# A change to a kernel

A Trainium2 kernel in raw Bass. Each change is traced through the code before it is run; then its result is given, and at the end why.

## The inputs

From the reference program:

~~~python
D_MODEL = 1024
BATCH = 1
SEQ = 512
DEPTH = 2
DEC_BATCH = 1
DEC_SEQ = 32
PAST_LEN = 128
CHUNK = 64
Q_BLOCK = 128
N_A_LAYERS = DEPTH // 2
N_B_LAYERS = DEPTH - N_A_LAYERS
SB_HEAD_DIM = 64
SB_HEADS = D_MODEL // SB_HEAD_DIM
SB_WIDTH = SB_HEADS * SB_HEAD_DIM
MLA_NOPE = 128
MLA_ROPE = 64
MLA_V = 128
MLA_QK = MLA_NOPE + MLA_ROPE
MLA_HEADS = D_MODEL // MLA_V
MLA_WIDTH = MLA_HEADS * MLA_V
KV_LORA = D_MODEL // 2
Q_LORA = D_MODEL // 2
ROPE_THETA = 10000.0
EPS = 1e-6
NEG_BIG = -1e30
kernel_name = "sb_mla_yoco_stream_step"
_drawn_inputs = setup_inputs
def setup_inputs(seed: int = 0) -> dict:
    key = jax.random.key(seed)
    ks = iter(jax.random.split(key, 32))
    def nrm(shape, scale=1.0):
        return jax.random.normal(next(ks), shape, jnp.float32) * scale
    def gain(shape):
        return 1.0 + 0.1 * nrm(shape)
    d = D_MODEL
    return {
        "x_prompt": nrm((BATCH, SEQ, d)),
        "x_sample": nrm((DEC_BATCH, DEC_SEQ, d)),
        "cache_sb_k": nrm((N_A_LAYERS, DEC_BATCH, PAST_LEN, SB_HEADS, SB_HEAD_DIM)),
        "cache_sb_v": nrm((N_A_LAYERS, DEC_BATCH, PAST_LEN, SB_HEADS, SB_HEAD_DIM)),
        "cache_mla_latent": nrm((DEC_BATCH, PAST_LEN, KV_LORA)),
        "cache_mla_kpe": nrm((DEC_BATCH, PAST_LEN, MLA_ROPE)),
        "g_pre_a": gain((N_A_LAYERS, d)),
        "w_in_a": nrm((N_A_LAYERS, d, 4 * SB_WIDTH), d ** -0.5),
        "g_q_a": gain((N_A_LAYERS, SB_HEAD_DIM)),
        "g_k_a": gain((N_A_LAYERS, SB_HEAD_DIM)),
        "w_o_a": nrm((N_A_LAYERS, SB_WIDTH, d), SB_WIDTH ** -0.5),
        "g_kv": gain((d,)),
        "w_kv_a": nrm((d, KV_LORA + MLA_ROPE), d ** -0.5),
        "g_kv_a": gain((KV_LORA,)),
        "g_kpe": gain((MLA_ROPE,)),
        "w_kv_b": nrm((KV_LORA, MLA_HEADS * (MLA_NOPE + MLA_V)), KV_LORA ** -0.5),
        "g_knope": gain((MLA_NOPE,)),
        "g_pre_b": gain((N_B_LAYERS, d)),
        "w_in_b": nrm((N_B_LAYERS, d, Q_LORA + MLA_WIDTH), d ** -0.5),
        "g_qa": gain((N_B_LAYERS, Q_LORA)),
        "w_q_b": nrm((N_B_LAYERS, Q_LORA, MLA_HEADS * MLA_QK), Q_LORA ** -0.5),
        "g_qn": gain((N_B_LAYERS, MLA_NOPE)),
        "g_qp": gain((N_B_LAYERS, MLA_ROPE)),
        "w_o_b": nrm((N_B_LAYERS, MLA_WIDTH, d), MLA_WIDTH ** -0.5),
        "g_final": gain((d,)),
    }
def setup_inputs(seed=0):
    import zlib
    import numpy as np
    out = dict(_drawn_inputs(seed))
    spreads = {}
    factors = {'g_q_a': 3.416, 'g_knope': 8.0, 'g_pre_b': 5.516, 'g_qa': 8.0, 'g_qn': 8.0, 'g_qp': 8.0}
    for name, (base, spread) in spreads.items():
        noise = np.random.default_rng([zlib.crc32(name.encode()), seed]).standard_normal(out[name].shape)
        drawn = base * np.exp(spread * noise) if base else spread * noise
        out[name] = __import__('jax').numpy.asarray(drawn.astype(out[name].dtype))
    for name, factor in factors.items():
        out[name] = (out[name] * factor).astype(out[name].dtype)
    return out
~~~

## The kernel

This version passes the check below. Parts that the changes do not touch are left out, as marked.

~~~python
from contextlib import ExitStack
import numpy as np
import concourse.bass as bass
from concourse import mybir
F32 = mybir.dt.float32
F32R = mybir.dt.float32r
BF16 = mybir.dt.bfloat16
ALU = mybir.AluOpType
ACT = mybir.ActivationFunctionType
AX = mybir.AxisListType
P = 128
D = 1024
KD = D // P
SEQ, SMP, PAST = 512, 32, 128
NT = SEQ // P
TT = NT + 1
TOK = SEQ + SMP
HALF = TOK // 2
FLAT = KD * TOK + P - SMP
HD = 64
NP = D // P
# ... lines 22 to 25 left out
MP = NH // 2
# ... lines 27 to 34 left out
EPS = 1e-6
BIG = -1e30
G_OA, G_LAT, G_KPE, G_QA, G_GATE, G_D, G_OB = NP, NP + 2, NP + 3, NP + 4, NP + 5, NP + 7, NP + 7 + MP
LA = 320
LB = KV + ROPE - LA
PIECES = 4
COLS = {g: KD * 512 for g in range(G_OB + 2)}
COLS[G_LAT], COLS[G_KPE] = KD * LA, KD * LB
for _g in range(G_D, G_OB):
    COLS[_g] = KL * WD
UA = 1 + 2 * NT
UNIT_A = [None] + [(h, i) for i in reversed(range(NT)) for h in range(2)]
OA = 1 + NT
# ... lines 48 to 56 left out
DVE_A = [("C", 0), ("N", 0), ("C", 1), ("S", 0), ("N", 1), ("D", 0), ("O", 0), ("C", 2), ("W", 0), ("D", 1), ("C", 3),
         ("N", 2), ("M", 0), ("N", 3), ("O", 1), ("D", 2), ("D", 3), ("O", 2), ("G", 0), ("O", 3), ("W", 1), ("V", 0),
         ("W", 2), ("W", 3), ("G", 1), ("O", 4), ("H", 0)]
START_A = [("C", 0), ("N", 0), ("C", 1), ("N", 1), ("W", 0), ("X", 0), ("C", 2), ("N", 2), ("W", 1), ("X", 1), ("C", 3),
           ("N", 3), ("W", 2), ("M", 0), ("X", 2), ("G", 0), ("X", 3), ("W", 3), ("V", 0), ("X", 4), ("G", 1), ("Z", 0)]
# ... lines 62 to 74 stand in the diff
CD = len(CHUNKS)
CHUNK_D = {s: n for n, s in enumerate(CHUNKS)}
TURN = {"B": "Z", "Q": "X", "K": "Y"}
# ... lines 78 to 134 left out
def build(nc, a, out, scratch):
    x_p = a["x_prompt"][0].rearrange("(t p) d -> p t d", p=P)
    x_s = a["x_sample"][0]
# ... lines 138 to 151 left out
    with ExitStack() as ctx:
        base = (nc.sbuf_base + 63) // 64 * 64
# ... lines 154 to 165 left out
        def alias(name, shape, off, dt=F32):
            return place(name, shape, dt, off)
        ident = keep("ident", [P, P])
# ... lines 169 to 183 left out
        neg_half = keep("neg_half", [P, 4])
# ... lines 185 to 195 left out
        row_ss = keep("row_ss", [P, 3, TT])
        row_ms = keep("row_ms", [P, 3, TT])
        row_r = keep("row_r", [P, 3, TT])
        end_ms = keep("end_ms", [P, 8])
        half_ms, smp_ss, smp_ms, smp_r = end_ms[:, 0:NT], end_ms[:, 4:5], end_ms[:, 5:6], end_ms[:, 6:7]
# ... lines 201 to 203 left out
        raw = keep("raw", [P, KD * 512])
# ... lines 205 to 207 left out
        ht = [keep(f"ht{s}", [P, FLAT], F32R) for s in ("hi", "lo")]
# ... lines 209 to 214 stand in the diff
        vtok, o = alias("vtok", [P, 2, NT, P], o)
# ... lines 216 to 224 left out
        sgate, o = alias("sgate", [P, 2, TOK], o)
# ... lines 226 to 236 left out
        gated, o = alias("gated", [P, TOK], o)
        sq_s, o = alias("sq_s", [P, P], o)
        x2, o = alias("x2", [P, TT, D], o_s)
        xn, o = alias("xn", [P, TT, D], o)
        dump, _ = alias("dump", [P, D], o)
# ... lines 242 to 285 left out
        same = alias("same", [P, P], top - 512)[0]
        ys = alias("ys", [P, 2, P], top - 1536)[0]
        g_ys = alias("g_ys", [P, 2, P], top - 2560)[0]
        assert o_prob <= top - 2560
        bank = [ctx.enter_context(nc.psum_tensor(f"bank{b}", [P, 512], F32)) for b in range(8)]
        XTB = [(bank[4], bank[5]), (bank[2], bank[3])]
        LAB, QAB = [bank[2], bank[0], bank[1]], [bank[1], bank[0]]
        PRJ, SCR, TRB, OUT, XB = bank[0:2], bank[2:4], bank[4:6], bank[6], bank[7]
        def sem(name):
            return ctx.enter_context(nc.semaphore(name))
        s_hi = sem("s_hi")
        s_lo = sem("s_lo")
        s_raw = [sem(f"s_raw{j}") for j in range(PIECES)]
# ... lines 299 to 309 left out
        s_glo = sem("s_glo")
        s_x2d = [sem(f"s_x2d{i}") for i in range(TT)]
        s_rows_g = sem("s_rows_g")
        s_x2sum = sem("s_x2sum")
        s_x2out = sem("s_x2out")
        s_ct = sem("s_ct")
        s_latc = sem("s_latc")
        s_latn = sem("s_latn")
# ... lines 318 to 332 left out
        s_stay = sem("s_stay")
# ... lines 334 to 337 left out
        s_odone = sem("s_odone")
        s_gcol = sem("s_gcol")
        s_xn = sem("s_xn")
# ... lines 341 to 351 left out
        s_ghi = sem("s_ghi")
        s_zeros_b = sem("s_zeros_b")
        s_yprod = sem("s_yprod")
        s_ct_lo = sem("s_ct_lo")
        s_ct_hi = sem("s_ct_hi")
# ... lines 357 to 362 stand in the diff
        s_lata = sem("s_lata")
# ... lines 364 to 381 left out
        s_row_ss = sem("s_row_ss")
# ... lines 383 to 393 left out
        s_same = sem("s_same")
        s_ys_d = sem("s_ys_d")
# ... lines 396 to 404 left out
        s_row_ms = sem("s_row_ms")
        s_row_r = sem("s_row_r")
# ... lines 407 to 418 left out
        def raw_count(g):
            return 32 * (g + 1)
# ... lines 421 to 423 left out
        def acol(t, k, tile, width=TOK):
            return t[:, k * width + tile * P:k * width + tile * P + P]
        def row_tiles(g, j, slot, cols):
            m, n = gain_row(g)
# ... lines 428 to 433 stand in the diff
            return qn2[:, sl, 2 * NOPE:QR].rearrange("p (h s d) -> p h s d", h=2, s=2)[:, :, s, :]
        def three(eng, dst, pairs, ready=None):
            n = len(pairs)
            for k, (st, mv) in enumerate(pairs):
# ... lines 438 to 445 left out
        def _(sp):
            def load_group(g, piece, js=range(PIECES)):
                for j in js:
                    if not isinstance(g, int) or g:
                        known = isinstance(g, int)
                        split = j + 1
                        if known:
                            split = max(split, min(PIECES, -(-(j + 1) * COLS[g] // COLS[g - 1])))
                        sp.wait_ge(s_hi, PIECES * (g - 1) + split)
# ... lines 455 to 460 stand in the diff
                v = raw[:, :].rearrange("p (k f c) -> p k f c", k=KD, f=4)
                load_group(g, lambda j: [(v[:, k, :, :], w_in[:, k, :, bass.ds(g * P, P)])
                                         for k in (2 * j, 2 * j + 1)], js)
            def load_cols(g, w, c0, n, js=range(PIECES)):
# ... lines 465 to 553 left out
            sp.wait_ge(s_glo, NP)
            sp.wait_ge(s_kout, 16 * NP)
# ... lines 556 to 562 stand in the diff
                             (sin_t[:, :, :], a["rope_sin"].rearrange("(t p) d -> p t d", p=P))]:
                sp.dma_start(dst, src).then_inc(s_rope_d, 16)
            sp.dma_start(g_lat[:, :], a["g_kv_a"].rearrange("(a n) -> a n", a=1).to_broadcast([P, KV])).then_inc(s_rows_g, 16)
# ... lines 566 to 577 stand in the diff
            load_late(G_QA)
            for i, t in enumerate(ORDER):
                n = P if t < NT else SMP
                sp.wait_ge(s_latn, i + 1)
# ... lines 582 to 589 left out
            sp.dma_start(g_fin[:, :], a["g_final"].rearrange("(a n) -> a n", a=1).to_broadcast([P, D])).then_inc(s_gfin, 16)
            g_by_group = a["g_final"].rearrange("(a h j c) -> a h j c", a=1, h=2, j=4)
# ... lines 592 to 599 stand in the diff
            sp.wait_ge(s_latout, 32 * TT)
            for t in range(NT):
                sp.dma_start(x2e[:, t, :], scratch[t * P:(t + 1) * P, :]).then_inc(s_x2in[t], 16)
            y_by_group = y_s[0].rearrange("t (h j c) -> t h j c", h=2, j=4)
            sp.wait_ge(s_ys_n, 1)
            for j in range(4):
                sp.dma_start(y_by_group[:, :, j, :], ys[j * SMP:(j + 1) * SMP, :, :]).then_inc(s_yout, 16)
# ... lines 607 to 613 left out
        def _(pe):
            def weights(g):
                pe.wait_ge(s_hi, PIECES * (g + 1))
                pe.wait_ge(s_lo, PIECES * (g + 1))
            def piece(g, kn=KD):
                def ready(k):
                    if k * PIECES % kn == 0:
                        pe.wait_ge(s_hi, PIECES * g + k * PIECES // kn + 1)
                        pe.wait_ge(s_lo, PIECES * g + k * PIECES // kn + 1)
                return ready
            def sample_k(k):
                for j in range(3):
                    mm = pe.matmul(XB[j * SMP:(j + 1) * SMP, 0:P], hs[:, k, :],
                                   raw[:, k * 512 + j * P:k * 512 + (j + 1) * P], start=(k == 0), stop=(k == KD - 1),
                                   skip_group_check=True)
# ... lines 629 to 713 left out
            def out_a(p, par, o):
# ... lines 715 to 730 left out
                for j in range(i + 1):
                    for h in range(2):
                        r = slice(h * HD, (h + 1) * HD)
                        mm = pe.matmul(OUT[r, i * P:(i + 1) * P], vtok[:, par, j, r], wt[:, i % 2, j, h, :],
# ... lines 735 to 758 stand in the diff
                            proj_a(q, qpar, n)
                            if not att and n + 3 < NT:
                                turn_x(n + 3)
                        elif what == "M" and not (isinstance(q, int) and q + 1 >= NP):
# ... lines 763 to 778 left out
            def turn_x(t):
# ... lines 780 to 782 left out
                for j in range(2):
                    if begun(2 * (i - 2) + j + 1):
                        pe.wait_ge(s_xt_lo, 2 * (i - 2) + j + 1)
                    for k in range(KD // 2):
                        K = j * KD // 2 + k
# ... lines 788 to 806 left out
            pe.wait_ge(s_dve_c, CA * NP)
            pe.wait_ge(s_xev, XA * NP)
            step_a(7, 1, ahead=False)
            def residual(n, ks=range(KD)):
                for k in ks:
                    mm = residual_k(n, k)
# ... lines 813 to 850 stand in the diff
                    ([acol(ht[m], k, ORDER[i]) for m in range(2)], [wcol(G_LAT, m, k, 0, LA, LA) for m in range(2)])
                    for k in range(KD)], piece(G_LAT) if i == 0 else None).then_inc(s_lata, 1)
            def lat_b(i):
                if begun(i - 1):
                    pe.wait_ge(s_latn, i - 1)
                if i == 1:
                    pe.wait_ge(s_ct_lo, 2 * (TT - 1))
# ... lines 858 to 860 left out
            def lat_turn(i):
# ... lines 862 to 868 left out
                if i < TT:
                    pe.wait_ge(s_latn, i + 1)
# ... lines 871 to 873 left out
                for k in range(KL):
# ... lines 875 to 883 stand in the diff
            lat_b(2)
            pe.wait_ge(s_ct_lo, 2 * TT)
# ... lines 886 to 1107 left out
            for t in range(NT):
# ... lines 1109 to 1111 left out
                mm.then_inc(s_yprod, 1)
                if t == 0:
                    pe.wait_ge(s_same, 8)
                    pe.wait_ge(s_ys_ss, 1)
                    pe.matmul(XB[:, 2 * P:2 * P + 1], same[:, :], smp_ss[:, :], start=True,
                              stop=True).then_inc(s_ys_fold, 1)
        def last_reader(g):
# ... lines 1119 to 1125 stand in the diff
                return s_latm, TT
            if g == G_GATE + 1:
                return s_latm, 2 * TT
            return s_proj, CA * NP + NH * (g - G_D + 1)
        def last_reader_d(h):
            if isinstance(h, int) and h < 0:
# ... lines 1132 to 1138 stand in the diff
            return t[:, j * KD // 2 * TOK:(j + 1) * KD // 2 * TOK].rearrange(
# ... lines 1140 to 1145 stand in the diff
                n = cols // PIECES
                act.wait_ge(s_raw[j], raw_count(g))
                if gain_row(g):
                    for hi, _, w, scale in row_tiles(g, j, slot, cols):
                        last = nc.scalar.activation(hi, w, ACT.Copy, scale=scale)
                    last.then_inc(s_hi, 1)
                    return
                c = slice(j * n, (j + 1) * n)
                nc.scalar.activation(whi[slot][:, c], raw[:, c], ACT.Copy).then_inc(s_hi, 1)
            def split_group(g):
                if g > 1:
                    sem, n = last_reader(g)
                    act.wait_ge(sem, n)
                for j in range(PIECES):
                    split_piece(g, j, g % 2, COLS[g])
            def square_x(t):
# ... lines 1162 to 1165 left out
                nc.scalar.activation(dump_x[0:n, :], x_in[0:n, t, :], ACT.Square,
                                     accum_out=row_ss[0:n, 0, t:t + 1]).then_inc(s_row_ss, 1)
# ... lines 1168 to 1236 left out
            def stay_a(p, par, u):
# ... lines 1238 to 1242 left out
                nc.scalar.activation(stay[0:r, ub, SEQ - n:SEQ], SCR[ub][0:r, 0:n], ACT.Sigmoid,
                                     scale=-1.0).then_inc(s_stay, 1)
            def wtev_a(p, par, u):
                ub = (par + u) % 2
                act.wait_ge(s_tr, UA * p + u + 1)
                if u == 0:
                    if begun(OA * (p - 1) + 1):
                        act.wait_ge(s_av, OA * (p - 1) + 1)
                    nc.scalar.activation(wts[:, :, :],
                                         TRB[ub][:, 0:2 * P].rearrange("p (j c) -> p j c", j=2)[:, :, 0:2 * SMP],
                                         ACT.Copy).then_inc(s_wtev, 1)
# ... lines 1254 to 1259 left out
                nc.scalar.activation(wt[:, i % 2, 0:i + 1, h, :],
                                     TRB[ub][:, 0:(i + 1) * P].rearrange("p (j c) -> p j c", j=i + 1),
# ... lines 1262 to 1268 stand in the diff
                        q, qpar = p + 1, 1 - par
# ... lines 1270 to 1304 left out
            step_a(6, 0)
# ... lines 1306 to 1342 stand in the diff
                if t != NT:
                    nc.scalar.activation(turned(latt[0], lat_slot(t), P), bank[4][:, :].rearrange("p (k c) -> p k c", k=KL),
                                         ACT.Copy).then_inc(s_lat_hi, 1)
# ... lines 1346 to 1349 left out
                nc.scalar.activation(dst, bank[5][:, 0:n], ACT.Copy).then_inc(s_kpet_e, 1)
            def qa_hi(t):
                n = P
                act.wait_ge(s_latx, LT + t + 1)
                nc.scalar.activation(turned(qat[0], t, n, width=SEQ),
                                     bank[4][:, :].rearrange("p (k c) -> p k c", k=KL)[:, :, 0:n],
                                     ACT.Copy).then_inc(s_lat_hi, 1)
# ... lines 1357 to 1361 left out
            def square_b(i):
                act.wait_ge(s_latm, i + 1)
                b = bank[3 + 3 * (i % 2)]
# ... lines 1365 to 1371 stand in the diff
            lat_hi(0)
            square_a(3)
            split_late(G_QA, 0)
# ... lines 1375 to 1384 left out
            for t in range(TT):
                act.wait_ge(s_latm, TT + t + 1)
                act.wait_ge(s_lat_ss, TT + t)
                nc.scalar.activation(sqc[:, :], QAB[t % 2][:, :], ACT.Square,
                                     accum_out=lat_ss[:, TT + t, 0:1]).then_inc(s_lat_ss, 1)
# ... lines 1390 to 1531 left out
        def _(pool):
            def split_piece(g, j, slot, cols):
                n = cols // PIECES
                c = slice(j * n, (j + 1) * n)
                pool.wait_ge(s_hi, PIECES * g + j + 1)
                nc.gpsimd.tensor_tensor(wlo[slot][:, c], raw[:, c], whi[slot][:, c].bitcast(F32),
                                        ALU.subtract).then_inc(s_lo, 1)
            def split_group(g):
                if g > 1:
                    sem, n = last_reader(g)
                    pool.wait_ge(sem, n)
                for j in range(PIECES):
                    split_piece(g, j, g % 2, COLS[g])
# ... lines 1545 to 1573 left out
            nc.gpsimd.affine_select(out=seen[:, SEQ - P:SEQ], in_=seen[:, SEQ - P:SEQ], compare_op=ALU.is_gt, fill=1.0,
                                    base=0, pattern=[[-1, P]], channel_multiplier=1).then_inc(s_masks, 1)
            for h in range(2):
                r = slice(h * SMP, (h + 1) * SMP)
                pool.wait_ge(s_masks, 4 + h)
                nc.gpsimd.affine_select(out=seen_s[r, PAST:SKEY], in_=seen_s[r, PAST:SKEY], compare_op=ALU.is_gt,
                                        fill=1.0, base=0, pattern=[[-1, SMP]],
                                        channel_multiplier=1).then_inc(s_masks, 1)
# ... lines 1582 to 1590 left out
            def sample_r(g):
                r = slice(0, 2 * SMP)
                pool.wait_ge(s_smp_ms, g + 1)
                nc.gpsimd.tensor_tensor(rstd_s[r, :], msq_s[r, :], neg_half[r, 0:2], ALU.pow).then_inc(s_smp_r, 1)
            def step_a(p, par, att=True, ahead=True):
                for what, n in DVE_A if att else START_A:
# ... lines 1597 to 1600 left out
                    elif what == "M" and ahead and not (isinstance(p, int) and p + 2 >= NP):
                        sample_r(p + 2)
# ... lines 1603 to 1617 stand in the diff
                if n < TT:
                    nc.gpsimd.tensor_tensor(lat_ss[:, n, 0:1], lat_ss[:, n, 0:1], lat_ss[:, n, 2:3],
                                            ALU.add).then_inc(s_lat_sum, 1)
                    pool.wait_ge(s_lat_sum, n + 1)
                nc.gpsimd.tensor_scalar(lat_ms[:, n, 0:1], lat_ss[:, n, 0:1], 1.0 / KV, EPS,
                                        ALU.mult, ALU.add).then_inc(s_lat_ms, 1)
# ... lines 1624 to 1649 left out
            def rope_lo(q, t):
                pool.wait_ge(s_qhi, NT * q + t + 1)
                nc.gpsimd.tensor_tensor(rope_part(t % 2, 1), pe_tmp2[:, 0, :].rearrange("p (h d) -> p h d", h=2),
                                        rope_part(t % 2, 0), ALU.subtract).then_inc(s_qlo, 1)
# ... lines 1654 to 1658 left out
                        rope_lo(p + 1, CHUNKS[n][1])
# ... lines 1660 to 1671 stand in the diff
                                        ALU.add).then_inc(s_half_ms, 1)
            def second_half(t):
                pool.wait_ge(s_half_ss, NT + t + 1)
                pool.wait_ge(s_half_ms, NT + t)
                nc.gpsimd.tensor_scalar(row_ms[:, 2, t:t + 1], row_ss[:, 2, t:t + 1], 1.0 / D, half_ms[:, t:t + 1],
                                        ALU.mult, ALU.add).then_inc(s_half_ms, 1)
                pool.wait_ge(s_half_ms, NT + t + 1)
                nc.gpsimd.tensor_tensor(row_r[:, 2, t:t + 1], row_ms[:, 2, t:t + 1], neg_half[:, 0:1],
                                        ALU.pow).then_inc(s_row_r, 1)
# ... lines 1681 to 1688 left out
        def _(dve):
# ... lines 1690 to 1707 left out
            def split_piece(g, j, slot, cols):
                n = cols // PIECES
                c = slice(j * n, (j + 1) * n)
                dve.wait_ge(s_hi, PIECES * g + j + 1)
                if gain_row(g):
                    for hi, lo, w, scale in row_tiles(g, j, slot, cols):
                        last = v.scalar_tensor_tensor(out=lo, in0=w, scalar=scale, in1=hi.bitcast(F32), op0=ALU.mult,
                                                      op1=ALU.subtract)
                    last.then_inc(s_lo, 1)
                    return
                v.tensor_tensor(wlo[slot][:, c], raw[:, c], whi[slot][:, c].bitcast(F32),
                                ALU.subtract).then_inc(s_lo, 1)
            def split_late(g, j):
                if j == 0:
                    sem, n = last_reader(g)
                    dve.wait_ge(sem, n)
                split_piece(g, j, g % 2, COLS[g])
# ... lines 1725 to 1741 left out
            v.tensor_scalar(g_s[0:SMP, :, :], g_s[0:SMP, :, :], HD ** -0.5, None, ALU.mult).then_inc(s_gscale, 1)
# ... lines 1743 to 1749 stand in the diff
                dve.wait_ge(s_sqd, NT * q + c + 1)
                if begun(NT * q + c - 1):
                    dve.wait_ge(s_rs, NT * q + c - 1)
                v.tensor_reduce(ssq[:, sl, :], sq[:, :].rearrange("p (a d) -> p a d", a=4), AX.X,
                                ALU.add).then_inc(s_msq_d, 1)
                dve.wait_ge(s_msq_d, NT * q + c + 1)
                v.tensor_scalar(msq[:, sl, :], ssq[:, sl, :], 1.0 / HD, EPS, ALU.mult, ALU.add).then_inc(s_mean, 1)
# ... lines 1757 to 1796 left out
            def weight_a(p, par, u):
# ... lines 1798 to 1804 left out
                dve.wait_ge(s_left, UA * p + u + 1)
                if begun(UA * p + u - 1):
                    dve.wait_ge(s_tr, UA * p + u - 1)
                v.tensor_tensor(wgt[0:r, ub, 0:n], left[0:r, ub, SEQ - n + 1:SEQ + 1], left[0:r, ub, SEQ - n:SEQ],
                                ALU.subtract).then_inc(s_wgt, 1)
            def gate_out(p, par, o):
                dve.wait_ge(s_av, OA * p + o + 1)
                if o == 0:
                    if begun(p):
# ... lines 1814 to 1823 stand in the diff
                        if not att and n + 3 < NT:
# ... lines 1825 to 1857 left out
                step_a(2 * i + 2, 0)
# ... lines 1859 to 1887 stand in the diff
            def rotary_norm(src, r, gain):
# ... lines 1889 to 1917 left out
            def qa_lo(t):
# ... lines 1919 to 1925 left out
                v.tensor_tensor(turned(qat[1], t, n, width=SEQ),
                                bank[4][:, :].rearrange("p (k c) -> p k c", k=KL)[:, :, 0:n],
# ... lines 1928 to 1934 stand in the diff
                dve.wait_ge(s_lat_r, i + 1)
# ... lines 1936 to 1938 left out
                v.scalar_tensor_tensor(out=lat[:, t, LA:KV], in0=b[:, 0:KV - LA], scalar=lat_r[:, i, 0:1],
                                       in1=g_lat[:, LA:KV], op0=ALU.mult, op1=ALU.mult).then_inc(s_latn, 1)
# ... lines 1941 to 2128 left out
            dve.wait_ge(s_lo, PIECES * (G_D + 1))
# ... lines 2130 to 2132 left out
            gated_lo(KD - 1)
            for j in range(1, PIECES):
                split_piece(G_OB + 1, j, (G_OB + 1) % 2, COLS[G_OB + 1])
            def add_y(t, nh):
                c = slice(nh * 512, (nh + 1) * 512)
                dve.wait_ge(s_yprod, 2 * TT + NT * nh + t + 1)
                v.tensor_tensor(x2e[:, t, c], bank[t][:, :], x2e[:, t, c], ALU.add).then_inc(s_ysum, 1)
            def norm_y(t):
                dve.wait_ge(s_row_r, 2 * TT + t + 1)
                for nh in range(2):
                    c = slice(nh * 512, (nh + 1) * 512)
                    v.scalar_tensor_tensor(out=x2e[:, t, c], in0=x2e[:, t, c], scalar=row_r[:, 2, t:t + 1],
                                           in1=g_fin[:, c], op0=ALU.mult, op1=ALU.mult).then_inc(s_yn, 1)
            def add_sample(nh):
# ... lines 2147 to 2153 stand in the diff
                add_y(t, 0)
# ... lines 2155 to 2157 left out
            v.tensor_scalar(smp_ms[:, :], XB[:, 2 * P:2 * P + 1], 1.0 / D, EPS, ALU.mult, ALU.add).then_inc(s_ys_ms, 1)
# ... lines 2159 to 2172 left out
def kernel(**inputs):
# ... lines 2174 to 2181 left out
    scratch = nc.dram_tensor("x2_scratch", (TT * P, D), F32, kind="Internal").ap()
# ... lines 2183 to 2185 left out
~~~

## The check

Each version is built for the chip and then run in the instruction-level simulator with its race detector on. The run must end, and the outputs must be finite and agree with the reference within bounds. A version can fail by a data race, a semaphore race, a deadlock, NaN or inf, wrong values, a read of memory that it has not written, or a refusal by the build. The simulator fills memory that was never written with NaN and refuses most reads of bytes that still belong to an earlier tile.

## Change 1, to the kernel above

~~~diff
--- before.py
+++ after.py
@@ -62,13 +62,13 @@
 PE_Z = [("S", 0), ("D", 0), ("R", 0), ("D", 1), ("T", 0), ("R", 1), ("T", 1), ("O", 0), ("R", 2), ("T", 2), ("D", 2),
         ("R", 3), ("O", 1), ("T", 3), ("R", 4), ("T", 4), ("D", 3), ("R", 5), ("O", 2), ("T", 5), ("R", 6), ("T", 6),
         ("R", 7), ("O", 3), ("R", 8), ("T", 7), ("R", 9), ("T", 8), ("R", 10), ("O", 4)]
-PE_Z += [("R", r) for r in range(11, 3 * (KD - 1))]
+PE_Z += [("J", 0)] + [("R", r) for r in range(11, 3 * (KD - 1))]
 ACT_Z = [("S", 0), ("D", 0), ("T", 0), ("D", 1), ("T", 1), ("T", 2), ("D", 2), ("T", 3), ("T", 4), ("D", 3), ("T", 5),
-         ("T", 6), ("T", 7), ("T", 8), ("H", 0), ("W", 0), ("W", 1), ("W", 2), ("W", 3)]
+         ("T", 6), ("T", 7), ("T", 8), ("H", 0), ("W", 0), ("W", 1)]
 DVE_Z = [("S", 0), ("D", 0), ("D", 1), ("O", 0), ("D", 2), ("O", 1), ("D", 3), ("O", 2), ("O", 3), ("O", 4), ("H", 0),
-         ("W", 0), ("W", 1), ("W", 2), ("W", 3)]
-RES_BANK = [3, 0, 1, 7, 2, 3, 0, 2, 0, 1]
-RES_FREE = {TT: 1, TT + 1: 2, TT + 2: 5, TT + 3: 7, TT + 4: 3}
+         ("W", 0), ("W", 1)]
+RES_BANK = [0, 1, 7, 3, 0, 1, 3, 1]
+RES_FREE = {NT: 1, NT + 1: 2, NT + 2: 4, NT + 3: 6}
 ORDER = [NT] + list(range(NT))
 UNIT_D = [None] + [(h, i) for h in range(2) for i in reversed(range(NT))]
 CHUNKS = [("B", NT)] + [(w, t) for t in range(NT) for w in "QK"] + [("K", TT)]
@@ -209,6 +209,7 @@
         o_gt = at[0]
         gt = [keep(f"gt{s}", [P, FLAT], F32R) for s in ("hi", "lo")]
         o_s = at[0]
+        gt_f = alias("gt_f", [P, KD * TOK], o_gt)[0]
         x_in, _ = alias("x_in", [P, TT, D], o_gt)
         qkt, o = alias("qkt", [P, 2, 2, SEQ], o_s)
         qs, o = alias("qs", [P, 2, 2 * SMP], o)
@@ -357,6 +358,9 @@
         s_lat_lo = sem("s_lat_lo")
         s_kpet_e = sem("s_kpet_e")
         s_krl = sem("s_krl")
+        s_res_smp = sem("s_res_smp")
+        s_x2smp = sem("s_x2smp")
+        s_x2fold = sem("s_x2fold")
         s_qhi = sem("s_qhi")
         s_qlo = sem("s_qlo")
         s_latx = sem("s_latx")
@@ -428,6 +432,9 @@
             for K in range(j * KD // PIECES, (j + 1) * KD // PIECES):
                 c = slice(K * n, (K + 1) * n)
                 yield whi[slot][:, c], wlo[slot][:, c], raw[:, c], g_col[:, m, K:K + 1]
+        def sample_gated(k):
+            c = k * TOK + SEQ
+            return gt_f[:, bass.ds(c, SMP)]
         def lat_slot(t):
             return min(t, NT)
         def rope_part(sl, s):
@@ -455,6 +462,8 @@
                         sp.wait_ge(s_lo, PIECES * (g - 1) + split)
                         if not known or g <= NP:
                             sp.wait_ge(s_smp, PIECES * (g - 1) + split)
+                        if known and G_OA < g <= G_LAT:
+                            sp.wait_ge(s_res_smp, g - G_OA)
                     for dst, src in piece(j):
                         sp.dma_start(dst, src).then_inc(s_raw[j], 16)
             def load_pair(g, js=range(PIECES)):
@@ -556,7 +565,9 @@
             for i in range(2):
                 sp.wait_ge(s_vout[i], 8 * NP)
                 sp.wait_ge(s_sout[i], 16 * NP)
-            sp.dma_start(x2[0:SMP, NT, :], x_s).then_inc(s_x2d[NT], 16)
+            x_by_group = x_s.rearrange("t (h j c) -> t h j c", h=2, j=4)
+            for j in range(4):
+                sp.dma_start(ys[j * SMP:(j + 1) * SMP, :, :], x_by_group[:, :, j, :]).then_inc(s_x2d[NT], 16)
             for t in range(NT):
                 sp.dma_start(x2[:, t, :], x_p[:, t, :]).then_inc(s_x2d[t], 16)
             for dst, src in [(cos_t[:, :, :], a["rope_cos"].rearrange("(t p) d -> p t d", p=P)),
@@ -566,12 +577,11 @@
             sp.dma_start(g_qar[:, :], a["g_qa"].to_broadcast([P, KV])).then_inc(s_rows_g, 16)
             load_late(G_LAT)
             load_late(G_KPE)
-            for i, t in enumerate(ORDER):
-                n = P if t < NT else SMP
-                sp.wait_ge(s_x2sum, TT + i + 1)
-                sp.dma_start(scratch[t * P:t * P + n, :], x2[0:n, t, :]).then_inc(s_x2out, 16)
+            for t in range(NT):
+                sp.wait_ge(s_x2sum, NT + t + 1)
+                sp.dma_start(scratch[t * P:(t + 1) * P, :], x2[:, t, :]).then_inc(s_x2out, 16)
             sp.wait_ge(s_ct, 2 * TT)
-            sp.wait_ge(s_x2out, 16 * TT)
+            sp.wait_ge(s_x2out, 16 * NT)
             sp.dma_start(lat[:, TT, :], a["cache_mla_latent"][0]).then_inc(s_latc, 16)
             for h in range(2):
                 sp.dma_start(kpe[:, TT, h * ROPE:(h + 1) * ROPE], a["cache_mla_kpe"][0]).then_inc(s_latc, 16)
@@ -592,8 +602,6 @@
             for j in range(4):
                 r = slice(j * SMP, (j + 1) * SMP)
                 sp.dma_start(g_ys[r, :, :], g_by_group[:, :, j, :].to_broadcast([SMP, 2, P])).then_inc(s_ys_d, 16)
-                sp.dma_start(ys[r, :, :], scratch[SEQ:TOK, :].rearrange("t (h j c) -> t h j c", h=2, j=4)[:, :, j, :]
-                             ).then_inc(s_ys_d, 16)
             sp.wait_ge(s_ys_prod, 1)
             load_late(G_OB + 1)
             sp.wait_ge(s_score2, UA * MP)
@@ -735,24 +743,38 @@
                                        start=(j == 0), stop=(j == i))
                 mm.then_inc(s_av, 1)
             def residual_k(n, k):
-                i, nh = n % TT, n // TT
-                st = [acol(gt[m], k, ORDER[i]) for m in range(2)]
+                t, nh = n % NT, n // NT
+                st = [acol(gt[m], k, t) for m in range(2)]
                 mv = [wcol(G_OA + nh, m, k, 0, 512, 512) for m in range(2)]
                 b = bank[RES_BANK[n]][:, :]
                 pe.matmul(b, st[0], mv[0], start=(k == 0), stop=False)
                 pe.matmul(b, st[0], mv[1], start=False, stop=False)
                 return pe.matmul(b, st[1], mv[0], start=False, stop=(k == KD - 1))
             def early_k(r):
-                n, k = 1 + r // (KD - 1), r % (KD - 1)
-                if n == 1:
+                n, k = r // (KD - 1), r % (KD - 1)
+                if n == 0:
                     piece(G_OA)(k)
                     pe.wait_ge(s_ghi, k + 1)
                     pe.wait_ge(s_glo, k + 1)
                 residual_k(n, k)
+            def residual_sample(nh):
+                if nh == 0:
+                    pe.wait_ge(s_odone, OA * (NP - 1) + 1)
+                    pe.wait_ge(s_stay, UA * NP)
+                for k in range(KD):
+                    if k % 2 == 0:
+                        pe.wait_ge(s_raw[k // 2], raw_count(G_OA + nh))
+                    for j in range(4):
+                        mm = pe.matmul(bank[2][j * SMP:(j + 1) * SMP, nh * P:(nh + 1) * P], sample_gated(k),
+                                       raw[:, k * 512 + j * P:k * 512 + (j + 1) * P], start=(k == 0), stop=(k == KD - 1),
+                                       skip_group_check=True)
+                mm.then_inc(s_res_smp, 1)
             def step_a(p, par, att=True, ahead=True):
                 for what, n in START_A if not att else PE_A if ahead else PE_Z:
                     if what == "R":
                         early_k(n)
+                    elif what == "J":
+                        residual_sample(0)
                     elif what in AHEAD:
                         q, qpar = p + 1, 1 - par
                         if what == "C":
@@ -813,38 +835,50 @@
                 mm.then_inc(s_yprod, 1)
             def turn_x2(i):
                 t = ORDER[i]
-                n = P if t < NT else SMP
                 pe.wait_ge(s_xn, TT + i + 1)
                 for j in range(2):
                     if begun(2 * (i - 2) + j + 1):
                         pe.wait_ge(s_ct_lo, 2 * (i - 2) + j + 1)
+                    b = bank[4 + 2 * (i % 2) + j]
+                    if t == NT:
+                        pe.transpose(b[:, 0:P], xn[:, NT, j * P:(j + 1) * P], ident[:, :]).then_inc(s_ct, 1)
+                        continue
                     for k in range(KD // 2):
                         K = j * KD // 2 + k
-                        mm = pe.transpose(bank[4 + 2 * (i % 2) + j][:, k * P:k * P + n],
-                                          xn[0:n, t, K * P:(K + 1) * P], ident[0:n, 0:n])
+                        mm = pe.transpose(b[:, k * P:(k + 1) * P], xn[:, t, K * P:(K + 1) * P], ident[:, :])
                     mm.then_inc(s_ct, 1)
             pe.wait_ge(s_stay, UA * NP)
             for k in range(KD - 2):
-                residual_k(0, k)
-            pe.wait_ge(s_zeros_b, 2)
+                residual_k(NT - 1, k)
             pe.wait_ge(s_ghi, NP)
             pe.wait_ge(s_glo, NP)
-            residual(0, range(KD - 2, KD))
-            for n in range(1, TT - 1):
+            for n in range(NT - 1):
                 residual(n, [KD - 1])
-            residual(TT - 1)
-            weights(G_OA + 1)
-            for i in range(TT):
-                pe.wait_ge(s_x2sum, RES_FREE[TT + i])
-                residual(TT + i)
-                if i:
-                    turn_x2(i - 1)
+            residual(NT - 1, range(KD - 2, KD))
+            residual_sample(1)
+            for t in range(NT):
+                n = NT + t
+                pe.wait_ge(s_x2sum, RES_FREE[n])
+                for k in range(KD):
+                    if t == 0:
+                        piece(G_OA + 1)(k)
+                    mm = residual_k(n, k)
+                mm.then_inc(s_yprod, 1)
+                if t == 0:
+                    pe.wait_ge(s_same, 8)
+                    pe.wait_ge(s_row_ss, TT + 1)
+                    pe.matmul(bank[2][:, 2 * P:2 * P + 1], same[:, :], smp_ss[:, :], start=True,
+                              stop=True).then_inc(s_x2fold, 1)
+                else:
+                    turn_x2(t - 1)
             def lat_a(i):
                 ready = 2 * max(2, i + 1)
                 pe.wait_ge(s_ct_hi, ready)
                 pe.wait_ge(s_ct_lo, ready)
-                if i < 3:
-                    pe.wait_ge(s_x2sum, 2 * TT - 2 + i)
+                if i == 0:
+                    pe.wait_ge(s_row_ms, TT + 1)
+                elif i < 3:
+                    pe.wait_ge(s_x2sum, NT + 1 if i == 1 else 2 * NT)
                 else:
                     pe.wait_ge(s_latn, i - 2)
                 three(pe, LAB[i % 3][:, 0:LA], [
@@ -875,9 +909,11 @@
                     pe.transpose(bank[4][:, k * P:(k + 1) * P], lat[:, t, k * P:(k + 1) * P], ident[:, :])
                 pe.transpose(bank[5][:, 0:P], kpe[:, t, :], ident[:, :]).then_inc(s_latx, 1)
             lat_a(0)
+            turn_x2(TT - 2)
             lat_a(1)
             turn_x2(TT - 1)
             lat_a(2)
+            pe.wait_ge(s_x2sum, 2 * NT)
             lat_b(0)
             lat_b(1)
             lat_a(3)
@@ -1119,7 +1155,7 @@
             if not isinstance(g, int) or g < G_LAT:
                 return s_proj, CA * (g - 1)
             if g <= G_KPE:
-                return s_yprod, TT * (1 + g - G_LAT)
+                return s_yprod, NT * (1 + g - G_LAT)
             if g == G_QA:
                 return s_lata, TT
             if g <= G_GATE:
@@ -1132,7 +1168,7 @@
                 return last_reader(G_D + 1)
             return s_proj2, CD * (h + 1)
         def gt_pair(t, p):
-            return t[:, bass.ds(p * TOK, TOK)]
+            return t[:, bass.ds(p * TOK, SEQ)]
         def turned(t, tile, n, k=KL, width=LS * P):
             return t[:, 0:k * width].rearrange("p (k c) -> p k c", k=k)[:, :, tile * P:tile * P + n]
         def half_turned(t, j, tile, n):
@@ -1140,6 +1176,10 @@
                 "p (k c) -> p k c", k=KD // 2)[:, :, tile * P:tile * P + n]
         def blocks(b, n):
             return b[:, :].rearrange("p (k c) -> p k c", k=KD // 2)[:, :, 0:n]
+        def turned_x2(i):
+            for j in range(2):
+                b = bank[4 + 2 * (i % 2) + j]
+                yield j, b[:, 0:P].rearrange("p (k c) -> p k c", k=KD // 2) if i == 0 else blocks(b, P)
         @block.scalar
         def _(act):
             def split_piece(g, j, slot, cols):
@@ -1262,7 +1302,7 @@
                                      ACT.Copy).then_inc(s_wtev, 1)
             def out_hi(p):
                 act.wait_ge(s_odone, OA * (p + 1))
-                nc.scalar.activation(gt_pair(gt[0], p), gated[:, :], ACT.Copy).then_inc(s_ghi, 1)
+                nc.scalar.activation(gt_pair(gt[0], p), gated[:, 0:SEQ], ACT.Copy).then_inc(s_ghi, 1)
             def step_a(p, par, att=True, ahead=True):
                 for what, n in START_A if not att else ACT_A if ahead else ACT_Z:
                     if what in AHEAD:
@@ -1306,37 +1346,45 @@
             step_a(7, 1, ahead=False)
             def square_x2(i):
                 t = ORDER[i]
-                n = P if t < NT else SMP
-                act.wait_ge(s_x2sum, TT + i + 1)
                 act.wait_ge(s_row_ss, TT + i)
-                nc.scalar.activation(dump[0:n, :], x2[0:n, t, :], ACT.Square,
-                                     accum_out=row_ss[0:n, 1, i:i + 1]).then_inc(s_row_ss, 1)
+                if t == NT:
+                    act.wait_ge(s_x2smp, 1)
+                    nc.scalar.activation(dump[:, 0:2 * P], ys[:, :, :].rearrange("p h c -> p (h c)"), ACT.Square,
+                                         accum_out=smp_ss[:, :]).then_inc(s_row_ss, 1)
+                    return
+                act.wait_ge(s_x2sum, NT + t + 1)
+                nc.scalar.activation(dump[:, :], x2[:, t, :], ACT.Square,
+                                     accum_out=row_ss[:, 1, i:i + 1]).then_inc(s_row_ss, 1)
             def norm_x2(i):
                 t = ORDER[i]
-                n = P if t < NT else SMP
                 act.wait_ge(s_row_r, TT + i + 1)
-                nc.scalar.activation(xn[0:n, t, :], x2[0:n, t, :], ACT.Copy,
-                                     scale=row_r[0:n, 1, i:i + 1]).then_inc(s_xn, 1)
+                if t == NT:
+                    nc.scalar.activation(xn[:, NT, 0:2 * P], ys[:, :, :].rearrange("p h c -> p (h c)"), ACT.Copy,
+                                         scale=smp_r[:, :]).then_inc(s_xn, 1)
+                    return
+                nc.scalar.activation(xn[:, t, :], x2[:, t, :], ACT.Copy, scale=row_r[:, 1, i:i + 1]).then_inc(s_xn, 1)
             def x2_hi(i):
                 t = ORDER[i]
                 n = P if t < NT else SMP
-                for j in range(2):
+                for j, b in turned_x2(i):
                     act.wait_ge(s_ct, 2 * i + j + 1)
-                    nc.scalar.activation(half_turned(ht[0], j, t, n), blocks(bank[4 + 2 * (i % 2) + j], n),
-                                         ACT.Copy).then_inc(s_ct_hi, 1)
-            split_group(G_LAT)
+                    nc.scalar.activation(half_turned(ht[0], j, t, n), b, ACT.Copy).then_inc(s_ct_hi, 1)
+            def split_late(g, j):
+                if j == 0:
+                    sem, n = last_reader(g)
+                    act.wait_ge(sem, n)
+                split_piece(g, j, g % 2, COLS[g])
+            for j in (2, 3):
+                split_piece(G_OA + 1, j, (G_OA + 1) % 2, COLS[G_OA + 1])
             for i in range(TT):
                 square_x2(i)
                 if i:
                     x2_hi(i - 1)
                 norm_x2(i)
+                if i < PIECES:
+                    split_late(G_LAT, i)
             split_group(G_KPE)
             x2_hi(TT - 1)
-            def split_late(g, j):
-                if j == 0:
-                    sem, n = last_reader(g)
-                    act.wait_ge(sem, n)
-                split_piece(g, j, g % 2, COLS[g])
             def lat_hi(i):
                 t = ORDER[i] if i < TT else TT
                 act.wait_ge(s_latx, i + 1)
@@ -1365,7 +1413,7 @@
                 nc.scalar.activation(sqc[:, LA:KV], b[:, 0:KV - LA], ACT.Square, accum_out=lat_ss[:, i, 2:3])
                 nc.scalar.activation(sq_pe[:, :], b[:, KV - LA:LB], ACT.Square,
                                      accum_out=lat_ss[:, i, 1:2]).then_inc(s_lat_ss, 1)
-            act.wait_ge(s_x2out, 16 * TT)
+            act.wait_ge(s_x2out, 16 * NT)
             for i in range(3):
                 square_a(i)
                 square_b(i)
@@ -1603,15 +1651,21 @@
             step_a(-1, 1, att=False)
             step_a(0, 0)
             pool.wait_ge(s_xt, 2 * TT)
-            nc.gpsimd.memset(gt[0][:, KD * TOK:FLAT].bitcast(F32), 0.0).then_inc(s_zeros_b, 1)
-            nc.gpsimd.memset(gt[1][:, KD * TOK:FLAT].bitcast(F32), 0.0).then_inc(s_zeros_b, 1)
             with pool.Fori(0, 2) as i:
                 step_a(2 * i + 1, 1)
                 step_a(2 * i + 2, 0)
             step_a(5, 1)
             step_a(6, 0)
             step_a(7, 1, ahead=False)
-            for i in range(TT):
+            pool.wait_ge(s_glo, NP)
+            nc.gpsimd.memset(same[:, :], 0.0).then_inc(s_same, 1)
+            for i in range(7):
+                pool.wait_ge(s_same, i + 1)
+                nc.gpsimd.affine_select(out=same[:, :], in_=same[:, :], compare_op=ALU.not_equal, fill=1.0,
+                                        base=(i - 3) * SMP, pattern=[[-1, P]], channel_multiplier=1).then_inc(s_same, 1)
+            pool.wait_ge(s_row_ms, TT + 1)
+            nc.gpsimd.tensor_tensor(smp_r[:, :], smp_ms[:, :], neg_half[:, 0:1], ALU.pow).then_inc(s_row_r, 1)
+            for i in range(1, TT):
                 rms_rows(1, i)
             def rms_lat(n):
                 pool.wait_ge(s_lat_ss, n + 1)
@@ -1660,12 +1714,6 @@
             step_d(-1, 1)
             for p in range(MP):
                 step_d(p, p % 2, ahead=p + 1 < MP)
-            pool.wait_ge(s_latn, 2 * TT)
-            nc.gpsimd.memset(same[:, :], 0.0).then_inc(s_same, 1)
-            for i in range(7):
-                pool.wait_ge(s_same, i + 1)
-                nc.gpsimd.affine_select(out=same[:, :], in_=same[:, :], compare_op=ALU.not_equal, fill=1.0,
-                                        base=(i - 3) * SMP, pattern=[[-1, P]], channel_multiplier=1).then_inc(s_same, 1)
             def first_half(t):
                 pool.wait_ge(s_half_ss, t + 1)
                 nc.gpsimd.tensor_scalar(half_ms[:, t:t + 1], row_ss[:, 1, t:t + 1], 1.0 / D, EPS, ALU.mult,
@@ -1743,7 +1791,7 @@
             dve.wait_ge(s_gscale, 4)
             def out_lo(p):
                 dve.wait_ge(s_ghi, p + 1)
-                v.tensor_tensor(gt_pair(gt[1], p), gated[:, :], gt_pair(gt[0], p).bitcast(F32),
+                v.tensor_tensor(gt_pair(gt[1], p), gated[:, 0:SEQ], gt_pair(gt[0], p).bitcast(F32),
                                 ALU.subtract).then_inc(s_glo, 1)
             def sums_a(q, par, c):
                 sl = c % 2
@@ -1814,10 +1862,12 @@
                         dve.wait_ge(s_ghi, p)
                     if begun(p):
                         dve.wait_ge(s_glo, p)
-                c0, n = (SEQ, SMP) if o == 0 else ((NT - o) * P, P)
-                b0 = 0 if o == 0 else c0
-                v.tensor_tensor(gated[:, c0:c0 + n], OUT[:, b0:b0 + n], sgate[:, par, c0:c0 + n],
-                                ALU.mult).then_inc(s_odone, 1)
+                if o == 0:
+                    v.tensor_tensor(sample_gated(p), OUT[:, 0:SMP], sgate[:, par, SEQ:TOK],
+                                    ALU.mult).then_inc(s_odone, 1)
+                    return
+                c = slice((NT - o) * P, (NT - o + 1) * P)
+                v.tensor_tensor(gated[:, c], OUT[:, c], sgate[:, par, c], ALU.mult).then_inc(s_odone, 1)
             def step_a(p, par, att=True, ahead=True):
                 for what, n in START_A if not att else DVE_A if ahead else DVE_Z:
                     if what == "C" and ahead:
@@ -1859,29 +1909,38 @@
             step_a(5, 1)
             step_a(6, 0)
             step_a(7, 1, ahead=False)
-            def add_x(i, nh):
-                t = ORDER[i]
-                n = P if t < NT else SMP
+            def add_x(t, nh):
                 c = slice(nh * 512, (nh + 1) * 512)
-                m = TT * nh + i
-                dve.wait_ge(s_x2d[t], 16)
-                dve.wait_ge(s_yprod, m + 1)
-                v.tensor_tensor(x2[0:n, t, c], bank[RES_BANK[m]][0:n, :], x2[0:n, t, c], ALU.add).then_inc(s_x2sum, 1)
+                n = NT * nh + t
+                if nh == 0:
+                    dve.wait_ge(s_x2d[t], 16)
+                dve.wait_ge(s_yprod, n + 1)
+                v.tensor_tensor(x2[:, t, c], bank[RES_BANK[n]][:, :], x2[:, t, c], ALU.add).then_inc(s_x2sum, 1)
             def x2_lo(i):
                 t = ORDER[i]
                 n = P if t < NT else SMP
-                for j in range(2):
+                for j, b in turned_x2(i):
                     dve.wait_ge(s_ct_hi, 2 * i + j + 1)
-                    v.tensor_tensor(half_turned(ht[1], j, t, n), blocks(bank[4 + 2 * (i % 2) + j], n),
-                                    half_turned(ht[0], j, t, n).bitcast(F32), ALU.subtract).then_inc(s_ct_lo, 1)
-            for i in range(TT):
-                add_x(i, 0)
-            for i in range(TT):
-                add_x(i, 1)
-                if i:
-                    x2_lo(i - 1)
-                if i < PIECES:
-                    split_late(G_LAT, i)
+                    v.tensor_tensor(half_turned(ht[1], j, t, n), b, half_turned(ht[0], j, t, n).bitcast(F32),
+                                    ALU.subtract).then_inc(s_ct_lo, 1)
+            for t in range(NT):
+                add_x(t, 0)
+            for j in (2, 3):
+                split_piece(G_OA + 1, j, (G_OA + 1) % 2, COLS[G_OA + 1])
+            dve.wait_ge(s_x2d[NT], 16 * 4)
+            dve.wait_ge(s_res_smp, 2)
+            v.tensor_tensor(ys[:, :, :], bank[2][:, 0:2 * P].rearrange("p (h c) -> p h c", h=2), ys[:, :, :],
+                            ALU.add).then_inc(s_x2smp, 1)
+            for t in range(NT):
+                add_x(t, 1)
+                if t == 0:
+                    dve.wait_ge(s_x2fold, 1)
+                    v.tensor_scalar(smp_ms[:, :], bank[2][:, 2 * P:2 * P + 1], 1.0 / D, EPS, ALU.mult,
+                                    ALU.add).then_inc(s_row_ms, 1)
+                else:
+                    x2_lo(t - 1)
+                split_late(G_LAT, t)
+            x2_lo(TT - 2)
             x2_lo(TT - 1)
             for j in range(PIECES):
                 split_late(G_KPE, j)
@@ -1928,7 +1987,7 @@
                                 turned(qat[0], t, n, width=SEQ).bitcast(F32), ALU.subtract).then_inc(s_lat_lo, 1)
             dve.wait_ge(s_rows_g, 32)
             dve.wait_ge(s_rope_d, 32)
-            dve.wait_ge(s_x2out, 16 * TT)
+            dve.wait_ge(s_x2out, 16 * NT)
             def lat_norm(i):
                 t = ORDER[i]
                 b = bank[3 + 3 * (i % 2)]
@@ -2147,7 +2206,7 @@
                 dve.wait_ge(s_ys_prod, nh + 1)
                 v.tensor_tensor(ys[:, nh, :], XB[:, nh * P:(nh + 1) * P], ys[:, nh, :], ALU.add).then_inc(s_ys_sum, 1)
             dve.wait_ge(s_gfin, 16)
-            dve.wait_ge(s_ys_d, 16 * 8)
+            dve.wait_ge(s_ys_d, 16 * 4)
             add_sample(0)
             for t in range(NT):
                 dve.wait_ge(s_x2in[t], 16)
~~~

### Trace

1. Hunks in order.
 - Tables: PE_Z gains ("J", 0); ACT_Z and DVE_Z lose W 2 and W 3; RES_BANK becomes eight entries; RES_FREE has keys 4..7.
 - SBUF and semaphores: `gt_f` aliases `gt` as F32. New names are `s_res_smp`, `s_x2smp`, `s_x2fold` and `sample_gated`.
 - SP: loads of groups 9 and 10 also wait on `s_res_smp`. x_s goes into `ys` by four DMAs, scratch stores drop to NT, and the late `ys` reload is gone.
 - PE: residual over NT tiles, `residual_sample` in bank 2, a fold matmul, a new `turn_x2` order and new `lat_a` waits.
 - `last_reader` uses `NT * (1 + g - G_LAT)`; `gt_pair` narrows to SEQ.
 - ACT: sample square and norm through `ys`; G_OA+1 pieces 2, 3 and G_LAT pieces are moved.
 - Pool: the gt pad memsets are removed, `same` is built earlier, and the sample pow is direct.
 - DVE: `gate_out` o == 0 writes `gt_f`; `add_x` covers NT tiles; the sample add and mean are new; `s_ys_d` wait becomes 64.

2. Does `sample_gated(0)` overwrite `x_in`, which starts at the same `o_gt`? The write follows `dve.wait_ge(s_av, OA * p + o + 1)`. PE issued the `turn_x` transposes of step -1 before that AV matmul, and the Trainium skill's TensorE page states that matmuls complete in program order. The x transposes are therefore finished. Columns k*544+512..543 are disjoint from `gt_pair`'s k*544..k*544+511. This holds for k = 0, 3 and 7 (3808+512+32 = 4352 = KD*TOK).

3. The removed pad memsets carried `s_zeros_b`, and PE's printed wait on it is gone. `acol(gt[m], k, t)` with t ≤ 3 ends at k*544+512, so neither the sample columns nor the pad are read as F32R.

4. `residual_sample(0)`: bank 2 is SCR[0]. It waits on `s_stay` UA*NP and follows all S and D entries of PE_Z. Each j writes its own 32-partition quadrant, so start at k = 0 clears only that quadrant. For nh = 1 the clear touches bits of finished nh = 0 columns, whose data stays. Raw at k*512+j*128 gives feature nh*512+j*128+c, which matches `ys` under "t (h j c)".

5. Raw reuse: can group 9 replace raw before J has read it? SP waits `s_res_smp` ≥ 9-8 = 1, and for group 10 it waits ≥ 2. Does that close a cycle with the W entries? ACT's W 0 waits raw 9, which waits J, which needs stays and O 0. Both precede W in ACT_Z and DVE_Z, as does H 0. No cycle there. G_OA+1 pieces 2 and 3 are split by ACT before the x2 loop and by DVE after `add_x(3, 0)`, before PE's `piece(G_OA + 1)` for k = 4..7 needs them.

6. Residual banks: n = 0..3 use 0, 1, 7, 3 and n = 4..7 use 0, 1, 3, 1. The waits are 1 (n=0 added), 2 (n=1), 4 (n=3) and 6 (n=5), each covering the previous holder. `turn_x2(1)` uses banks 6 and 7 after PE has seen `s_x2sum` 4, so bank 7 (n=2) is drained. `lat_a(0)` reuses bank 2 after `s_row_ms` TT+1, which follows DVE's reads of the sum and the fold; `lat_a(1)` waits 5 for bank 0; `lat_a(2)` waits 8 for bank 1; `lat_b(0)` follows 8 for bank 3.

7. Fold chain: DVE adds into `ys` (`s_x2smp` 1), ACT squares (`s_row_ss` 6), PE folds (`s_x2fold` 1), DVE forms the mean (`s_row_ms` 6), and Pool waits 6 before its pow and before `rms_rows(1, 1)`. Can Pool meet count 6 with another increment? Its own next increment comes only after that wait. PE's fold also needs `s_same` 8, and Pool starts `same` after `s_glo` 8; nothing circular.

8. Sample transpose: `xn[:, NT, j*128:...]` is 128×128 with rows j'*32+t. The output columns "(k c)" with k = 4, c = 32 land in `half_turned(..., NT, 32)` in the right K order. G_LAT's split waits `s_yprod` 4, exactly the four readers of G_OA; G_KPE waits 8, the readers of G_OA+1.

9. `ys` and `same` now live at the top of SBUF from the x2 phase onward. Whether a latent or Q buffer reaches there lies in left-out lines; nothing is concluded.

10. `s_yprod` is shared with the final projection. Before: `residual` 0..4 gave five and `residual(TT + i)` five, so 2*TT = 10 at the end of that phase. After: `residual` n = 0..2 and n = 3 give four, and the t loop's `mm.then_inc(s_yprod, 1)` gives four, so 8. `residual_sample` increments only `s_res_smp`.
 The late reader is `dve.wait_ge(s_yprod, 2 * TT + NT * nh + t + 1)` in `add_y`. No hunk covers it, so it still starts from 10.

11. By hand: the final projection makes one increment per (nh, t), eight in all; its nh = 1 loop `for t in range(NT): ... mm.then_inc(s_yprod, 1)` is printed. The nh = 0 half is left out, but the old waits 11..18 fit 10 + 8.
 Now the counts run 9..16. `add_y(0, 0)` waits 11, reached only after the third product. A middle one, `add_y(0, 1)`, waits 15, the seventh. `add_y(2, 1)` waits 17 and `add_y(3, 1)` waits 18, and neither value is ever reached.

12. Could another increment supply the missing two? The diff adds none to `s_yprod`, and left-out lines are identical in both versions, so the total is two below the old one. Extra slack in the old total would make the old waits stand for something other than their product; their form 2*TT + NT*nh + t + 1 names each product exactly. The suspicion stands: DVE stops before the last sums, their norms and stores never run, and the run cannot end.

13. Weighing: the x2 phase's banks, raw gating and fold close by their lines. The top-of-SBUF placement stays unseen. The stale base 2*TT in `add_y` against 2*NT produced is certain on every schedule. Forecast: a deadlock in the final output phase, with DVE waiting on `s_yprod` at 17 while it stays at 16.

Verdict before the run: it deadlocks (chance of passing: 4 in 100).

### Result

The version deadlocked.

~~~text
DeadlockException: Deadlock detected!
simulate(): machine quiescent with 53 timeline(s) still parked — deadlock:
  core 0 I-10026: parked on SemWait { wait: SyncWait { sync_type: semaphore, id: 177, ant_name: Some("s_yprod"), wait_mode: sem_ge_imm, wait_value: Some(14), wait_reg: None }, receive_overhead_ns: 7 }
  core 0 I-5667: parked on SemWait { wait: SyncWait { sync_type: semaphore, id: 224, ant_name: Some("s_ys_ss"), wait_mode: sem_ge_imm, wait_value: Some(1), wait_reg: None }, receive_overhead_ns: 29 }
[cut]
~~~

## Trying a fix

Steps 10 to 12 found this fault. The `s_yprod` wait for 14 is `add_y(3, 0)`; PE stops at 13, after t = 0 of the second half, parked on `s_ys_ss` 1. The stop therefore precedes the forecast 17. The base must be `2 * NT`; the message is cut.

~~~diff
--- before.py
+++ after.py
@@ -2195,5 +2195,5 @@
             def add_y(t, nh):
                 c = slice(nh * 512, (nh + 1) * 512)
-                dve.wait_ge(s_yprod, 2 * TT + NT * nh + t + 1)
+                dve.wait_ge(s_yprod, 2 * NT + NT * nh + t + 1)
                 v.tensor_tensor(x2e[:, t, c], bank[t][:, :], x2e[:, t, c], ALU.add).then_inc(s_ysum, 1)
             def norm_y(t):
~~~

The earlier phase leaves `s_yprod` at 8, so `add_y` now waits 9 to 16, one value for each product, and `add_y(3, 0)` needs 12, reached before PE waits on `s_ys_ss`. The printed `s_row_r` base `2 * TT` still holds, since that phase still makes five increments. What remains is a fault the deadlock hid: a race or wrong values where `ys` stays resident at the top of SBUF. That risk is moderate to small. Chance of passing: 86 in 100.

The patched version passed the check.

The run confirms the new base: the simulator, race detector included, accepts it, though the patched version was not run on a chip. It cures the fault; each wait again names its own product, no order is added and nothing of the change is given up. The count of 13, and PE as the engine parked on `s_ys_ss`, rest partly on left-out lines. No other printed place needs mending.

## Why change 1 failed

A threshold on a cumulative semaphore must count every increment up to the one it needs, and must be reached by increments that do not themselves depend on the wait; the code itself gives this rule. Before the change, ten residual products matched the base `2 * TT`, so each wait of `add_y` named its own product. A chip would be harmed too (not run). The Trainium skill's page on debugging hangs names unsatisfiable semaphore waits as a usual cause of kernel hangs.

The trace in hindsight. The forecast of a deadlock was right, and step 10 decided it with "8" against the base "2 * TT". The stall point was wrong. Step 13 says "waiting on `s_yprod` at 17 while it stays at 16"; the wait is 14, and the count is likely 13. Step 12 says "DVE stops before the last sums"; it stops at the fourth nh = 0 sum. Step 11 says "Now the counts run 9..16", and has `add_y(0, 1)` meet 15 at the seventh product; in the run the count stays below 14, so neither happens. All three passed over PE's printed `pe.wait_ge(s_ys_ss, 1)` after the t = 0 product. Step 11's nh = 0 half rested on left-out lines, and the reported 14 fits it. Step 9's doubt about `ys` and `same` is settled for the simulator by the patched version, which keeps that placement.

To carry over. When a change alters how often a phase increments a cumulative semaphore, recompute the base of every later wait on it, and check which waits the producer itself meets between its increments to find where the run first stops.
